# A change to a kernel

A Trainium2 kernel in raw Bass. Each change is traced through the code before it is run; then its result is given, and at the end why.

## The inputs

From the reference program:

~~~python
D_MODEL = 2048
BATCH = 1
SEQ = 256
DEPTH = 2
PLE_DIM = 256
RET_WIDTH = D_MODEL // 2
RET_HEADS = 4
RET_HEAD_DIM = RET_WIDTH // RET_HEADS
RET_CHUNK = 128
RET_ROT_BASE = 10000.0
ATT_HEAD_DIM = 64
ATT_WIDTH = D_MODEL - RET_WIDTH
ATT_HEADS = ATT_WIDTH // ATT_HEAD_DIM
ATT_KV_HEADS = ATT_HEADS // 8
KV_WIDTH = ATT_KV_HEADS * ATT_HEAD_DIM
WINDOW = 128
ROPE_THETA = 10000.0
MIX_WIDTH = RET_WIDTH + ATT_WIDTH
SPLIT_SIZES = [RET_WIDTH, RET_WIDTH, RET_WIDTH, RET_WIDTH, ATT_WIDTH, KV_WIDTH, KV_WIDTH]
IN_WIDTH = sum(SPLIT_SIZES)
SPLIT_POINTS = np.cumsum(SPLIT_SIZES)[:-1].tolist()
D_FF = 5632
CONV_WIDTH = 3
LN_EPS = 1e-5
GN_EPS = 1e-6
DEEPNORM_ALPHA = (2 * DEPTH) ** 0.25
DEEPNORM_BETA = (8 * DEPTH) ** -0.25
kernel_name = "hybrid_retention_swa_sink_deepnorm"
F32 = jnp.float32
~~~

The reference program's inputs, by name, type and shape:

~~~text
x: float32 [1, 256, 2048]
p: float32 [2, 1, 256, 256]
positions: int32 [1, 256]
w_in: float32 [2, 2048, 5376]
w_out: float32 [2, 2048, 2048]
ret_norm_g: float32 [2, 1024]
ret_norm_b: float32 [2, 1024]
attn_sinks: float32 [2, 16]
ln1_g: float32 [2, 2048]
ln1_b: float32 [2, 2048]
w_ffn_up: float32 [2, 2048, 11264]
ffn_conv_w: float32 [2, 3, 11264]
ffn_conv_b: float32 [2, 11264]
w_ffn_down: float32 [2, 5632, 2048]
ln2_g: float32 [2, 2048]
ln2_b: float32 [2, 2048]
w_ple_gate: float32 [2, 2048, 2048]
b_ple_gate: float32 [2, 2048]
w_ple_proj: float32 [2, 256, 2048]
~~~

## The kernel

This version passes the check below. Parts that the changes do not touch are left out, as marked.

~~~python
from contextlib import ExitStack, contextmanager
import numpy as np
import concourse.bass as bass
from concourse import mybir
F32 = mybir.dt.float32
F32R = mybir.dt.float32r
I32 = mybir.dt.int32
ALU = mybir.AluOpType
ACT = mybir.ActivationFunctionType
AX_X = mybir.AxisListType.X
P = 128
D_MODEL, SEQ, DEPTH, PLE_DIM = 2048, 256, 2, 256
D_FF = 5632
M = SEQ // P
KD = D_MODEL // P
RET_HEADS, RET_DIM = 4, 256
RET_WIDTH = RET_HEADS * RET_DIM
ATT_HEADS, ATT_KV, ATT_DIM = 16, 2, 64
ATT_WIDTH = ATT_HEADS * ATT_DIM
RQ, RK, RV, RG, AQ = (n * RET_WIDTH for n in range(5))
AK = AQ + ATT_WIDTH
AV = AK + ATT_KV * ATT_DIM
IN_WIDTH = AV + ATT_KV * ATT_DIM
FREQS = RET_DIM // 2 + ATT_DIM // 2
ALPHA = float((2 * DEPTH) ** 0.25)
LN_EPS, GN_EPS = 1e-5, 1e-6
MASKED = -3.0e38
PANEL = 2048
RAW_SLOTS, SPLIT_SLOTS = 4, 2
BANK = 512
FF_GROUP = 4
FF_GROUPS = D_FF // P // FF_GROUP
KFF = D_FF // P
KV_PANELS = 2
HALF_PANELS = 4
OUT_PANELS = KD
PLE_PANELS = PLE_DIM // P
UP_BODY = 8
GATE_PANELS = KD
KV_AT = 0
IN_AT = KV_AT + KV_PANELS
OUT_AT = IN_AT + AK // 512 * HALF_PANELS
PLE_AT = OUT_AT + OUT_PANELS
GATE_AT = PLE_AT + PLE_PANELS
UP_AT = GATE_AT + GATE_PANELS
DOWN_AT = UP_AT + FF_GROUPS * UP_BODY
PANELS = DOWN_AT + KFF
COPIES = M * (1 + AK // 512)
XT_BANKS = KD // 2
T_BANKS = 2 * XT_BANKS + 1
AQK_BANKS = 5
UNITS = M * ATT_KV * 2
TAPS = 2 * FF_GROUPS
BANKS_MADE = 3 * 7
NORMS = 4
HALVES = [first + n for first in (AQ, RQ, RK, RG, RV) for n in (0, 512)]
STEPS = OUT_AT - IN_AT + 8
AQ_MADE, RQ_MADE, RK_MADE, RG_MADE, RV_MADE = (HALF_PANELS * 2 * n for n in range(1, 6))
AQK_TRANSPOSE = {AQ_MADE + 2: (0, 1), AQ_MADE + 3: (2, 3), AQ_MADE + 4: (4,)}
AQK_PSUM = (4, 5, 6, 7, 6)
UNIT_START = AQ_MADE + 4
SCORES, MAXIMA, EXPONENTIALS, NORMALISE, TRANSPOSE_P, TAKE_P, ATTEND, TAKE_O = 0, 1, 2, 3, 3, 4, 4, 5
RQK_TRANSPOSE = {RG_MADE - 4: (0, 1), RG_MADE - 3: (4, 5), RG_MADE - 2: (2, 3), RG_MADE - 1: (6, 7)}
RET_SCORES = RG_MADE
SILU = RG_MADE + 1
RET_PV = (RG_MADE + 4, RV_MADE)
RQK_ORDER = [n for pair in RQK_TRANSPOSE.values() for n in pair]
RET_PSUM = (2, 3, 6, 7)
def unit(s, stage):
    n, odd = divmod(s - UNIT_START - stage, 2)
    return n if not odd and 0 <= n < UNITS else None
def layered(l, per_layer, n):
    return l * per_layer + n
class Chain:
    def __init__(self, eng, sem):
        self.eng, self.sem, self.base, self.n = eng, sem, 0, 0
    def __call__(self, instruction):
        instruction.then_inc(self.sem, 1)
        self.n += 1
        self.eng.wait_ge(self.sem, self.base + self.n)
    @contextmanager
    def loop(self, count, links):
        base, first = self.base, self.n
        with self.eng.Fori(0, count) as i:
            self.base = base + i * links
            yield i
            assert self.n - first == links, (self.n - first, links)
        self.base, self.n = base, first + count * links
PLE_BANKS = (1, 2, 3, 4, 5, 6, 7, 0)
SCALE = 160
TWO_PI = 6283185307179586476925286766559005768394338798750 * 2 ** SCALE // 10 ** 48
PERIODS = 4096
def angle_parts(value, lowest_bits):
    parts = []
    for bit in lowest_bits:
        unit = 2 ** (SCALE + bit)
        n = (2 * value + unit) // (2 * unit)
        parts.append(float(n) * 2.0 ** bit)
        value -= n * unit
    return parts
COARSE = angle_parts(TWO_PI * PERIODS, (8, 1, -6, -13, -20, -27, -34))
FINE = angle_parts(TWO_PI, (-9, -21, -33))
ROUND = 1.5 * 2.0 ** 23
def build(nc, a, out):
    with ExitStack() as ctx:
        def sb(name, shape, dt=F32):
            return ctx.enter_context(nc.sbuf_tensor(name, shape, dt))
        def sem(name):
            return ctx.enter_context(nc.semaphore(name))
        xt = sb("xt", [P, M, D_MODEL])
# ... lines 111 to 118 left out
        vec = sb("vec", [P, 2, D_MODEL])
# ... lines 120 to 129 left out
        small = sb("small", [P, 96])
# ... lines 131 to 150 left out
        ret_sig = vec[:, 1, :].rearrange("p (m c) -> p m c", m=M)
        ret_rot_a, ret_rot_b = vec[:, 1, 0:512], vec[:, 1, 512:1024]
        ple = scratch[:, 0:4096].rearrange("p (m c) -> p m c", m=M)
        tmp = [scratch[:, 4096:5120], scratch[:, 5120:6144]]
        conv_rows = scratch[:, 4096:4608].rearrange("p (k c) -> p k c", k=4)
        conv = scratch[:, 6144:6144 + 4 * 2 * KFF].rearrange("p (k c) -> p k c", k=4)
        stats = small[:, 0:48].rearrange("p (m s) -> p m s", m=M)
        moments = small[:, 48:52].rearrange("p (m s) -> p m s", m=M)
        rstd = small[:, 52:54]
        ret_moments = small[:, 0:16].rearrange("p (m h s) -> p m h s", m=M, h=RET_HEADS)
        ret_stats = small[:, 16:22]
        ret_rstd = small[:, 24:32].rearrange("p (m h) -> p m h", m=M)
        row_max = [small[:, 54 + 4 * u:58 + 4 * u] for u in range(2)]
        neg_max = [small[:, 62 + 4 * u:66 + 4 * u] for u in range(2)]
        sink_gap = [small[:, 70 + 4 * u:74 + 4 * u] for u in range(2)]
        row_sum = [small[:, 78 + 4 * u:82 + 4 * u] for u in range(2)]
        conv_group = small[:, 0:32].rearrange("p (k h c) -> p k h c", k=4, h=2)
        ps = ctx.enter_context(nc.psum_tensor("ps", [P, 8, BANK], F32))
        raw_arrived = [sem(f"raw_arrived{s}") for s in range(RAW_SLOTS)]
# ... lines 170 to 177 left out
        p_loaded = sem("p_loaded")
        sinks_loaded = sem("sinks_loaded")
        ret_vec_loaded = sem("ret_vec_loaded")
        ln_vec_loaded = sem("ln_vec_loaded")
        ple_vec_loaded = sem("ple_vec_loaded")
        conv_loaded = sem("conv_loaded")
        stored = sem("stored")
        angles_reduced = sem("angles_reduced")
        tables_made = sem("tables_made")
        x_normed = sem("x_normed")
        transposed = sem("transposed")
        xT_hi_done = sem("xT_hi_done")
        xT_lo_done = sem("xT_lo_done")
        proj_copied = sem("proj_copied")
        att_rotated = sem("att_rotated")
        ret_rotated = sem("ret_rotated")
        aqk_transposed = sem("aqk_transposed")
        aqk_copied = sem("aqk_copied")
        rqk_transposed = sem("rqk_transposed")
# ... lines 197 to 215 left out
        ret_silu = sem("ret_silu")
        ret_gains = sem("ret_gains")
        ret_gated = sem("ret_gated")
        ret_transposed = sem("ret_transposed")
        ret_hi = sem("ret_hi")
        ret_lo = sem("ret_lo")
        sums_taken = sem("sums_taken")
        ln_var = sem("ln_var")
        ln_std = sem("ln_std")
        ple_copied = sem("ple_copied")
        conv_transposed = sem("conv_transposed")
        conv_copied = sem("conv_copied")
        conv_begun = sem("conv_begun")
        conv_group_set = sem("conv_group_set")
        gate_conv = sem("gate_conv")
        gate_sigmoid = sem("gate_sigmoid")
        up_taken = sem("up_taken")
        ple_sums = sem("ple_sums")
        ple_sigmoid = sem("ple_sigmoid")
# ... lines 235 to 240 left out
        pool_step = sem("pool_step")
# ... lines 242 to 254 left out
        def stand_alone(eng):
            eng.sem_inc(waits_met, 1)
        block = ctx.enter_context(nc.Block())
        @block.sync
        def _(sp):
            def load(l, at, i, step, src, shape):
                s = at % RAW_SLOTS
                k, w = shape
                sp.wait_ge(panels_split, layered(l, PANELS, at + 1) + i * step)
                stand_alone(sp)
                sp.dma_start(raw[:, s, :].rearrange("p (k w) -> p k w", k=k),
                             src.rearrange("(k p) w -> p k w", p=P)).then_inc(raw_arrived[s], 16)
            sp.dma_start(freq, a["c_freq"].to_broadcast([P, FREQS])).then_inc(freq_loaded, 16)
            for m in range(M):
                sp.dma_start(position[:, m:m + 1],
                             a["positions"][0, m * P:(m + 1) * P].rearrange("(p o) -> p o", o=1)).then_inc(freq_loaded, 16)
            sp.dma_start(ident[:, :], a["c_ident"]).then_inc(ident_loaded, 16)
            for half, loaded in enumerate(x_loaded):
                cols = slice(half * 1024, (half + 1) * 1024)
                sp.dma_start(xt[:, :, cols], a["x"][0, :, cols].rearrange("(m p) c -> p m c", p=P)).then_inc(loaded, 16)
            with sp.Fori(0, DEPTH) as l:
                for n in range(KV_PANELS):
                    load(l, KV_AT + n, 0, 0, a["w_in"][l, n * 1024:(n + 1) * 1024, AK:IN_WIDTH], (8, 256))
                for q, col in enumerate(HALVES):
                    for j in range(HALF_PANELS):
                        load(l, IN_AT + HALF_PANELS * q + j, 0, 0,
                             a["w_in"][l, j * 512:(j + 1) * 512, col:col + 512], (4, 512))
                for n in range(8):
                    row, col = RET_WIDTH + (n % 4) * 256, (n // 4) * 1024
                    load(l, OUT_AT + n, 0, 0, a["w_out"][l, row:row + 256, col:col + 1024], (2, 1024))
                for n in range(8, OUT_PANELS):
                    load(l, OUT_AT + n, 0, 0, a["w_out"][l, (n - 8) * P:(n - 7) * P, :], (1, D_MODEL))
                for n in range(PLE_PANELS):
                    load(l, PLE_AT + n, 0, 0, a["w_ple_proj"][l, n * P:(n + 1) * P, :], (1, D_MODEL))
                for n in range(GATE_PANELS):
                    load(l, GATE_AT + n, 0, 0, a["w_ple_gate"][l, n * P:(n + 1) * P, :], (1, D_MODEL))
                with sp.Fori(0, FF_GROUPS) as i:
                    for j in range(UP_BODY):
                        load(l, UP_AT + j, i, UP_BODY,
                             a["w_ffn_up"][l, (j % 4) * 512:(j % 4 + 1) * 512,
                                           bass.ds(i * 512 + (j // 4) * D_FF, 512)], (4, 512))
                with sp.Fori(0, KFF // 4) as i:
                    for j in range(4):
                        load(l, DOWN_AT + j, i, 4, a["w_ffn_down"][l, bass.ds(i * 512 + j * P, P), :], (1, D_MODEL))
            sp.wait_ge(x_normed, 2 * NORMS * DEPTH + NORMS)
            sp.dma_start(out[0].rearrange("(m p) c -> p m c", p=P), xt[:, :, :]).then_inc(stored, 16)
            sp.wait_ge(stored, 16)
        @block.gpsimd
        def _(pool):
            link = Chain(pool, pool_step)
            for dst, src in ((band, "c_band"), (causal, "c_causal")):
                pool.dma_start(dst[:, :], a[src]).then_inc(consts_loaded, 16)
            pool.dma_start(decay[:, :, :], a["c_decay"]).then_inc(consts_loaded, 16)
            def everywhere(dst, row, signal):
                pool.dma_start(dst, row.to_broadcast([P, row.shape[1]])).then_inc(signal, 16)
            pool.wait_ge(tables_made, 1)
            pool.wait_ge(consts_loaded, 48)
            with link.loop(DEPTH, POOL_LINKS) as l:
                pool.wait_ge(x_normed, layered(l, 2 * NORMS, NORMS))
                stand_alone(pool)
                pool.dma_start(p_tok, a["p"][l, 0].rearrange("(m p) c -> p m c", p=P)).then_inc(p_loaded, 16)
                everywhere(sinks[:, :], a["attn_sinks"][bass.ds(l, 1), :], sinks_loaded)
                everywhere(vec[:, 0, 0:RET_WIDTH], a["ret_norm_g"][bass.ds(l, 1), :], ret_vec_loaded)
                everywhere(vec[:, 0, RET_WIDTH:], a["ret_norm_b"][bass.ds(l, 1), :], ret_vec_loaded)
                for n, first in enumerate((RQ, RK)):
                    pool.wait_ge(proj_copied, layered(l, COPIES, M * (1 + (RQ_MADE, RK_MADE)[n] // HALF_PANELS) + 1))
                    for m in range(M):
                        heads = proj[:, m, first:first + RET_WIDTH]
                        rotate(nc.gpsimd.tensor_tensor, link,
                               heads.rearrange("p (h e f) -> p h e f", e=2, f=RET_DIM // 2), 0, m, ret_rot_a, ret_rot_b)
                        heads = heads.rearrange("p (h c) -> p h c", c=RET_DIM)
                        factors = decay[:, m, RET_HEADS * n:RET_HEADS * (n + 1)].unsqueeze(2)
                        link(nc.gpsimd.tensor_tensor(
                            heads, heads, factors.to_broadcast([P, RET_HEADS, RET_DIM]), ALU.mult))
                    pool.sem_inc(ret_rotated, 1)
                pool.wait_ge(ret_silu, layered(l, 1, 1))
                pool.wait_ge(ret_vec_loaded, layered(l, 32, 32))
                silu = proj[:, :, RG:AQ]
                for dst, v in ((ret_sig, vec[:, 0, RET_WIDTH:]), (silu, vec[:, 0, 0:RET_WIDTH])):
                    link(nc.gpsimd.tensor_tensor(dst, silu, v.unsqueeze(1).to_broadcast([P, M, RET_WIDTH]), ALU.mult))
                pool.sem_inc(ret_gains, 1)
                pool.wait_ge(ret_gated, layered(l, 2, 2))
                stand_alone(pool)
                everywhere(vec[:, 1, :], a["ln1_g"][bass.ds(l, 1), :], ln_vec_loaded)
                everywhere(vec[:, 0, :], a["ln1_b"][bass.ds(l, 1), :], ln_vec_loaded)
                for k in range(3):
                    pool.dma_start(conv_rows[0:2 * KFF, k, :],
                                   a["ffn_conv_w"][l, k].rearrange("(c f) -> c f", f=P)).then_inc(conv_loaded, 16)
                pool.dma_start(conv_rows[0:2 * KFF, 3, :],
                               a["ffn_conv_b"][l].rearrange("(c f) -> c f", f=P)).then_inc(conv_loaded, 16)
                pool.wait_ge(x_normed, layered(l, 2 * NORMS, 2 * NORMS))
                stand_alone(pool)
                everywhere(vec[:, 0, :], a["b_ple_gate"][bass.ds(l, 1), :], ple_vec_loaded)
                everywhere(vec[:, 1, :], a["ln2_g"][bass.ds(l, 1), :], ln_vec_loaded)
                pool.wait_ge(ple_sums, layered(l, 4, 4))
                stand_alone(pool)
                everywhere(vec[:, 0, :], a["ln2_b"][bass.ds(l, 1), :], ln_vec_loaded)
        @block.scalar
        def _(act):
            link = Chain(act, act_step)
            def split(l, at, i=0, step=0):
                act.wait_ge(raw_arrived[at % RAW_SLOTS],
                            (layered(l, PANELS // RAW_SLOTS, at // RAW_SLOTS + 1) + i * (step // RAW_SLOTS)) * 16)
                act.wait_ge(panels_used, layered(l, PANELS, at + 1) + i * step)
                nc.scalar.copy(w_hi[:, at % SPLIT_SLOTS, :], raw[:, at % RAW_SLOTS, :]).then_inc(hi_split, 1)
            def used(l, n):
                return layered(l, PANELS, n + SPLIT_SLOTS)
            def take_transposed(l, first, banks=range(XT_BANKS)):
                for b in banks:
                    act.wait_ge(transposed, layered(l, T_BANKS, first + b + 1))
                    nc.scalar.copy(xT_hi[:, 2 * b:2 * b + 2, :].rearrange("p k t -> p (k t)"),
                                   ps[:, b, :]).then_inc(xT_hi_done, 1)
            def norm_root(l, first):
                for m in range(M):
                    act.wait_ge(ln_var, layered(l, 2 * M, first + m + 1))
                    nc.scalar.activation(rstd[:, m:m + 1], rstd[:, m:m + 1], ACT.Sqrt).then_inc(ln_std, 1)
            act.sem_inc(proj_copied, 1)
            act.wait_ge(angles_reduced, 2)
            nc.scalar.activation(sine[:, :, :], angle, ACT.Sin)
            nc.scalar.activation(cosine[:, :, :], fine_k, ACT.Sin).then_inc(tables_made, 1)
            with link.loop(DEPTH, 0) as l:
                take_transposed(l, 0, range(4))
                split(l, KV_AT)
                split(l, KV_AT + 1)
                take_transposed(l, 0, range(4, XT_BANKS))
                act.wait_ge(transposed, layered(l, T_BANKS, XT_BANKS + 1))
                nc.scalar.copy(pT_hi[:, :, :].rearrange("p k t -> p (k t)"), ps[:, 2, :]).then_inc(xT_hi_done, 1)
                split(l, IN_AT)
                act.wait_ge(panels_used, used(l, IN_AT))
                for m in range(M):
                    nc.scalar.copy(proj[:, m, AK:IN_WIDTH], ps[:, m, 0:256]).then_inc(proj_copied, 1)
                def take_half(q):
                    for m in range(M):
                        nc.scalar.copy(proj[:, m, HALVES[q]:HALVES[q] + 512],
                                       ps[:, 2 - 2 * (q % 2) + m, :]).then_inc(proj_copied, 1)
                def take_aqk(n):
                    act.wait_ge(aqk_transposed, layered(l, AQK_BANKS, n + 1))
                    dst = akT if n == 0 else aqT[:, 2 * n - 2:2 * n]
                    nc.scalar.copy(dst.rearrange("p c t -> p (c t)"), ps[:, AQK_PSUM[n], :]).then_inc(aqk_copied, 1)
                def exponentials(n):
                    u, keys = n % 2, P * (1 + n // 4)
                    act.wait_ge(max_done, layered(l, UNITS, n + 1))
                    for h in range(4):
                        nc.scalar.activation(probs[u][:, h, 0:keys], probs[u][:, h, 0:keys], ACT.Exp,
                                             bias=neg_max[u][:, h:h + 1], accum_out=row_sum[u][:, h:h + 1])
                    nc.scalar.activation(sink_gap[u], sink_gap[u], ACT.Exp).then_inc(exp_done, 1)
                def take_probsT(n):
                    u, keys = n % 2, P * (1 + n // 4)
                    act.wait_ge(probsT_done, layered(l, UNITS, n + 1))
                    for b in range(2):
                        nc.scalar.copy(
                            probsT[u][:, 2 * b:2 * b + 2, 0:keys],
                            ps[:, 6 + b, :].rearrange("p (h k) -> p h k", h=2)[:, :, 0:keys]).then_inc(probsT_copied, 1)
                def take_attention(n):
                    m, quad = n // 4, n % 4
                    act.wait_ge(att_done, layered(l, UNITS, n + 1))
                    nc.scalar.copy(attT[:, 2 * quad:2 * quad + 2, m, :],
                                   ps[:, 6, 0:256].rearrange("p (c t) -> p c t", c=2)).then_inc(att_copied, 1)
                def take_rqk(n):
                    act.wait_ge(rqk_transposed, layered(l, 8, RQK_ORDER.index(n) + 1))
                    dst = rqT[:, 2 * n:2 * n + 2] if n < 4 else rkT[:, 2 * n - 8:2 * n - 6]
                    nc.scalar.copy(dst.rearrange("p c t -> p (c t)"), ps[:, 4 + n % 2, :]).then_inc(rqk_copied, 1)
                def take_cross_scores(h):
                    act.wait_ge(ret_scores_done, layered(l, RET_HEADS, h + 1))
                    nc.scalar.copy(scoresT[h][:, 256:384], ps[:, 6 + h % 2, 256:384]).then_inc(ret_cross_copied, 1)
                def take_retention(h):
                    act.wait_ge(ret_done, layered(l, RET_HEADS, h + 1))
                    nc.scalar.copy(ret_y[:, :, h * 256:(h + 1) * 256],
                                   ps[:, 4 + h, :].rearrange("p (m c) -> p m c", m=M)).then_inc(ret_copied, 1)
                def ret_root(pair):
                    act.wait_ge(ret_var, layered(l, 2, pair + 1))
                    r = ret_rstd[:, :, 2 * pair:2 * pair + 2]
                    nc.scalar.activation(r, r, ACT.Sqrt).then_inc(ret_std, 1)
                def take_ret_transposed(pair):
                    for b in (2 * pair, 2 * pair + 1):
                        act.wait_ge(ret_transposed, layered(l, 4, b + 1))
                        nc.scalar.copy(xT_hi[:, 2 * b:2 * b + 2, :].rearrange("p k t -> p (k t)"),
                                       ps[:, RET_PSUM[b], :]).then_inc(ret_hi, 1)
                def split_attention(j):
                    act.wait_ge(panels_used, used(l, OUT_AT - (j < 2)))
                    act.wait_ge(att_copied, layered(l, UNITS, UNITS))
                    nc.scalar.copy(xT_hi[:, 8 + 2 * j:10 + 2 * j, :].rearrange("p c (m t) -> p c m t", m=M),
                                   attT[:, 2 * j:2 * j + 2, :, :]).then_inc(att_hi, 1)
# ... lines 438 to 512 left out
                def down_step(j, i):
                    split(l, DOWN_AT + j, i, 4)
                    act.wait_ge(panels_used, used(l, DOWN_AT + j - 3) + i * 4)
                    nc.scalar.copy(xT_hi[:, j % 4, :], work[:, bass.ds(i * (4 * SEQ) + j * SEQ, SEQ)]).then_inc(g_hi, 1)
# ... lines 517 to 534 left out
        def _(dve):
            link = Chain(dve, dve_step)
            tt, ts, stt = nc.vector.tensor_tensor, nc.vector.tensor_scalar, nc.vector.scalar_tensor_tensor
            def used(l, n):
                return layered(l, PANELS, n + SPLIT_SLOTS)
            def split(l, at, i=0, step=0):
                dve.wait_ge(hi_split, layered(l, PANELS, at + 1) + i * step)
                tt(w_lo[:, at % SPLIT_SLOTS, :], raw[:, at % RAW_SLOTS, :],
                   w_hi[:, at % SPLIT_SLOTS, :].bitcast(F32), ALU.subtract).then_inc(panels_split, 1)
            def take_transposed(l, first, banks=range(XT_BANKS)):
                for b in banks:
                    dve.wait_ge(xT_hi_done, layered(l, T_BANKS, first + b + 1))
                    tt(xT_lo[:, 2 * b:2 * b + 2, :].rearrange("p k t -> p (k t)"), ps[:, b, :],
                       xT_hi[:, 2 * b:2 * b + 2, :].rearrange("p k t -> p (k t)").bitcast(F32),
                       ALU.subtract).then_inc(xT_lo_done, 1)
            def bank_made(l, products, stage, b):
                if b < 7:
                    dve.wait_ge(banks_made, layered(l, BANKS_MADE, 7 * stage + b + 1))
                else:
                    dve.wait_ge(panels_used, used(l, products))
            def add_and_norm(l, products, stage, factor, norm, between=lambda: None):
                for b in range(8):
                    bank_made(l, products, stage, b)
                    part = xt[:, b // 4, (b % 4) * BANK:(b % 4 + 1) * BANK]
                    stt(part, part, factor, ps[:, b, :], ALU.mult, ALU.add).then_inc(sums_taken, 1)
                for m in range(M):
                    if m == 1:
                        between()
                    dve.wait_ge(sums_taken, layered(l, 16, 8 * norm + 4 * m + 4))
                    for n in range(4):
                        last = nc.vector.bn_stats(stats[:, m, 6 * n:6 * n + 6], xt[:, m, n * BANK:(n + 1) * BANK])
                    link(last)
                    stand_alone(dve)
                    link(nc.vector.bn_aggr(moments[:, m, :], stats[:, m, :]))
                    ts(rstd[:, m:m + 1], moments[:, m, 1:2], LN_EPS, None, ALU.add).then_inc(ln_var, 1)
                for m in range(M):
                    dve.wait_ge(ln_std, layered(l, 2 * M, norm * M + m + 1))
                    link(nc.vector.reciprocal(rstd[:, m:m + 1], rstd[:, m:m + 1]))
                dve.wait_ge(ln_vec_loaded, layered(l, 64, 32 * (1 + norm)))
                for part in range(NORMS):
                    m, cols = part % M, slice(part // M * 1024, part // M * 1024 + 1024)
                    x = xt[:, m, cols]
                    link(stt(x, x, moments[:, m, 0:1], vec[:, 1, cols], ALU.subtract, ALU.mult))
                    stt(x, x, rstd[:, m:m + 1], vec[:, 0, cols], ALU.mult, ALU.add).then_inc(x_normed, 1)
            dve.sem_inc(panels_split, RAW_SLOTS)
            dve.sem_inc(gate_conv, 1)
            dve.sem_inc(up_taken, 1)
            dve.sem_inc(x_normed, NORMS)
            dve.wait_ge(freq_loaded, 16 * (M + 1))
            link(nc.vector.tensor_copy(position_f[:, :], position[:, :]))
            for m in range(M):
                last = ts(angle[:, m, :], freq, position_f[:, m:m + 1], None, ALU.mult)
            link(last)
            def turns(dst, src, turn):
                link(ts(dst, src, 1.0 / turn, ROUND, ALU.mult, ALU.add))
                link(ts(dst, dst, ROUND, None, ALU.subtract))
            def less(k, part):
                link(stt(angle, k, -part, angle, ALU.mult, ALU.add))
            turns(coarse_k, angle, 2.0 * np.pi * PERIODS)
# ... lines 594 to 596 left out
            turns(fine_k, fine_k, 2.0 * np.pi)
            for k, part in ((fine_k, FINE[0]), (coarse_k, COARSE[3]), (fine_k, FINE[1]), (coarse_k, COARSE[4]),
                            (fine_k, FINE[2]), (coarse_k, COARSE[5]), (coarse_k, COARSE[6])):
                less(k, part)
            pi = float(np.nextafter(np.float32(np.pi), np.float32(0)))
            link(ts(angle, angle, pi, -pi, ALU.min, ALU.max))
            link(stt(fine_k, angle, -1.0, angle, ALU.mult, ALU.max))
            ts(fine_k, fine_k, -1.0, float(np.pi / 2), ALU.mult, ALU.add).then_inc(angles_reduced, 2)
            with link.loop(DEPTH, LINKS) as l:
                take_transposed(l, 0, range(4))
                split(l, KV_AT)
                split(l, KV_AT + 1)
                take_transposed(l, 0, range(4, XT_BANKS))
                dve.wait_ge(xT_hi_done, layered(l, T_BANKS, XT_BANKS + 1))
                tt(pT_lo[:, :, :].rearrange("p k t -> p (k t)"), ps[:, 2, :],
                   pT_hi[:, :, :].rearrange("p k t -> p (k t)").bitcast(F32), ALU.subtract).then_inc(xT_lo_done, 1)
                split(l, IN_AT)
                def rotate_attention(m):
                    dve.wait_ge(proj_copied, layered(l, COPIES, M * (1 + AQ_MADE // HALF_PANELS) + 1))
                    rotate(tt, link, proj[:, m, AQ:AV].rearrange("p (h e f) -> p h e f", e=2, f=ATT_DIM // 2),
                           RET_DIM // 2, m, rot_a, rot_b)
                    for kv in range(ATT_KV):
                        k = proj[:, m, AK + kv * ATT_DIM:AK + (kv + 1) * ATT_DIM]
                        last = nc.vector.tensor_copy(k_twice[:, m, kv, :, :],
                                                     k.unsqueeze(1).to_broadcast([P, 2, ATT_DIM]))
                    link(last)
                    dve.sem_inc(att_rotated, 1)
                def maxima(n):
                    u, quad, keys = n % 2, n % 4, P * (1 + n // 4)
                    mask = (band[:, P:] if n < 4 else band[:, :]).unsqueeze(1).to_broadcast([P, 2, keys])
                    dve.wait_ge(scores_done, layered(l, UNITS, n + 1))
                    if n >= 2:
                        dve.wait_ge(probsT_done, layered(l, UNITS, n - 1))
                    for e in range(2):
                        scores = ps[:, 4 + e, :].rearrange("p (c k) -> p c k", c=2)[:, :, 0:keys]
# ... lines 632 to 637 left out
                    ts(neg_max[u], row_max[u], -1.0, None, ALU.mult)
                    tt(sink_gap[u], sink, row_max[u], ALU.subtract).then_inc(max_done, 1)
                def normalise(n):
                    u, keys = n % 2, P * (1 + n // 4)
                    dve.wait_ge(exp_done, layered(l, UNITS, n + 1))
                    link(tt(row_sum[u], row_sum[u], sink_gap[u], ALU.add))
                    link(nc.vector.reciprocal(row_sum[u], row_sum[u]))
                    p = probs[u][:, :, 0:keys]
                    tt(p, p, row_sum[u].unsqueeze(2).to_broadcast([P, 4, keys]), ALU.mult).then_inc(probs_done, 1)
                def mask_scores(h):
                    dve.wait_ge(ret_cross_copied, layered(l, RET_HEADS, h + 1))
                    tt(scoresT[h][:, 0:256].rearrange("p (b t) -> p b t", b=2),
                       ps[:, 6 + h % 2, 0:256].rearrange("p (b t) -> p b t", b=2),
                       causal[:, :].unsqueeze(1).to_broadcast([P, 2, P]), ALU.mult).then_inc(ret_scores_masked, 1)
                def ret_statistics(pair):
                    for h in (2 * pair, 2 * pair + 1):
                        dve.wait_ge(ret_copied, layered(l, RET_HEADS, h + 1))
                        for m in range(M):
                            link(nc.vector.bn_stats(ret_stats, ret_y[:, m, h * RET_DIM:(h + 1) * RET_DIM]))
                            stand_alone(dve)
                            link(nc.vector.bn_aggr(ret_moments[:, m, h, :], ret_stats))
                    heads = slice(2 * pair, 2 * pair + 2)
                    ts(ret_rstd[:, :, heads], ret_moments[:, :, heads, 1], GN_EPS, None, ALU.add).then_inc(ret_var, 1)
                def ret_normalise(pair):
                    dve.wait_ge(ret_std, layered(l, 2, pair + 1))
                    r = ret_rstd[:, :, 2 * pair:2 * pair + 2]
                    link(nc.vector.reciprocal(r, r))
                    for m in range(M):
                        for h in (2 * pair, 2 * pair + 1):
                            y = ret_y[:, m, h * RET_DIM:(h + 1) * RET_DIM]
                            last = ts(y, y, ret_moments[:, m, h, 0:1], ret_rstd[:, m, h:h + 1], ALU.subtract, ALU.mult)
                    link(last)
                def ret_gate(pair):
                    dve.wait_ge(ret_gains, layered(l, 1, 1))
                    cols = slice(512 * pair, 512 * pair + 512)
                    y = ret_y[:, :, cols]
                    link(tt(y, y, proj[:, :, RG:AQ][:, :, cols], ALU.mult))
                    tt(y, y, ret_sig[:, :, cols], ALU.add).then_inc(ret_gated, 1)
                def take_ret_transposed(pair):
                    for b in (2 * pair, 2 * pair + 1):
                        dve.wait_ge(ret_hi, layered(l, 4, b + 1))
                        tt(xT_lo[:, 2 * b:2 * b + 2, :].rearrange("p k t -> p (k t)"), ps[:, RET_PSUM[b], :],
                           xT_hi[:, 2 * b:2 * b + 2, :].rearrange("p k t -> p (k t)").bitcast(F32),
                           ALU.subtract).then_inc(ret_lo, 1)
                def split_attention(j):
                    dve.wait_ge(att_hi, layered(l, 4, j + 1))
                    part = xT_hi[:, 8 + 2 * j:10 + 2 * j, :].rearrange("p c (m t) -> p c m t", m=M)
                    tt(xT_lo[:, 8 + 2 * j:10 + 2 * j, :].rearrange("p c (m t) -> p c m t", m=M),
                       attT[:, 2 * j:2 * j + 2, :, :], part.bitcast(F32), ALU.subtract).then_inc(att_lo, 1)
                dve.wait_ge(tables_made, 1)
                dve.wait_ge(consts_loaded, 48)
                dve.wait_ge(sinks_loaded, layered(l, 16, 16))
                for s in range(STEPS):
# ... lines 691 to 701 left out
                    if s == SILU + 1:
                        dve.wait_ge(ret_sigmoid, layered(l, 1, 1))
                        g = proj[:, :, RG:AQ]
                        tt(g, g, ret_sig, ALU.mult).then_inc(ret_silu, 1)
                    for pair in range(2):
                        if s == RET_PV[pair] + 1:
                            ret_statistics(pair)
                        if s == RET_PV[pair] + 2:
                            ret_normalise(pair)
                            ret_gate(pair)
                    if s in (RV_MADE - 1, RV_MADE):
                        for j in (2 * (s - RV_MADE + 1), 2 * (s - RV_MADE + 1) + 1):
                            split_attention(j)
                    if s == RV_MADE + 2:
                        take_ret_transposed(0)
                for n in range(8, OUT_PANELS):
                    split(l, OUT_AT + n + 1)
                add_and_norm(l, PLE_AT, 0, ALPHA, 0, lambda: split(l, PLE_AT + 1))
                take_transposed(l, XT_BANKS + 1, range(4))
                split(l, GATE_AT)
                take_transposed(l, XT_BANKS + 1, range(4, XT_BANKS))
                for n in range(GATE_PANELS):
                    split(l, GATE_AT + n + 1)
                def set_taps(half, i):
                    link(nc.vector.tensor_copy(conv_group[:, :, half, :],
                                               conv[:, :, bass.ds(i * FF_GROUP + half * KFF, FF_GROUP)]))
                    dve.sem_inc(conv_group_set, 1)
                def convolve(half, p, i):
                    group = work[:, bass.ds(i * (FF_GROUP * SEQ), FF_GROUP * SEQ)]
                    if p < 2:
                        dve.wait_ge(conv_begun, layered(l, 4 * FF_GROUPS, 2 * half + p + 1) + i * 4)
                        for back in (1, 2):
                            for c in (2 * p, 2 * p + 1):
# ... lines 735 to 743 left out
                    elif p == 2:
                        if half == 0:
                            dve.wait_ge(gate_sigmoid, layered(l, FF_GROUPS, 1) + i)
                        link(tt(group, group, tmp[half], ALU.mult))
                    else:
# ... lines 749 to 752 left out
                def finish_ple(n):
                    m, cols = n // 2, slice((n % 2) * 1024, (n % 2 + 1) * 1024)
                    dve.wait_ge(ple_sigmoid, layered(l, 4, n + 1))
                    link(tt(ple[:, m, cols], ple[:, m, cols], gate_sums[:, n, :], ALU.mult))
                    link(stt(xt[:, m, cols], xt[:, m, cols], ALPHA, ple[:, m, cols], ALU.mult, ALU.add))
                for n in range(4):
                    cols = slice((n % 2) * 1024, (n % 2 + 1) * 1024)
                    bank_made(l, UP_AT, 1, 2 * n + 1)
                    tt(gate_sums[:, n, :].rearrange("p (b c) -> p b c", b=2), ps[:, 2 * n:2 * n + 2, :],
                       vec[:, 0, cols].rearrange("p (b c) -> p b c", b=2), ALU.add).then_inc(ple_sums, 1)
                for n in range(4):
                    split(l, UP_AT + n + 1)
# ... lines 765 to 770 left out
                def down_step(j, i):
                    split(l, DOWN_AT + j, i, 4)
                    dve.wait_ge(g_hi, layered(l, KFF, j + 1) + i * 4)
                    tt(xT_lo[:, j % 4, :], work[:, bass.ds(i * (4 * SEQ) + j * SEQ, SEQ)],
                       xT_hi[:, j % 4, :].bitcast(F32), ALU.subtract).then_inc(g_split, 1)
# ... lines 776 to 796 left out
        def _(pe):
            mm = nc.tensor.matmul
            def panel(l, at, i, step, products, show=False):
                pe.wait_ge(panels_split, layered(l, PANELS, at + 1 + RAW_SLOTS) + i * step)
                for at_product, (bank, hi, lo, x_hi, x_lo, first, last, flip, wait) in enumerate(products):
                    if wait:
                        pe.wait_ge(*wait)
# ... lines 804 to 810 left out
                done.then_inc(panels_used, 1)
            def tokens_by_columns(s, k_chunks, width, x_slots, banks, first, last, xh=xT_hi, xl=xT_lo,
                                  order=None, waits={}):
                order = order or [(m, n) for m in range(M) for n in range((width + BANK - 1) // BANK)]
                found = []
                for k in range(k_chunks):
                    for m, n in order:
                        lo, hi = k * width + n * BANK, k * width + min(width, (n + 1) * BANK)
                        x = (slice(None), x_slots[k], slice(m * P, (m + 1) * P))
                        found.append((banks(m, n)[:, 0:hi - lo], w_hi[:, s, lo:hi], w_lo[:, s, lo:hi], xh[x], xl[x],
                                      first and k == 0, last and k == k_chunks - 1, False, waits.get((m, n))))
                return found
            def transpose(dst, src):
                return nc.tensor.transpose(dst, src, ident[:, :])
            def transpose_x(l, norm, banks=range(XT_BANKS)):
                for b in banks:
                    if b % 4 == 0:
                        pe.wait_ge(x_normed, layered(l, 2 * NORMS, NORMS * norm + (b // 4 + 1) * M))
                    if norm == 1:
                        pe.wait_ge(ple_copied, layered(l, 8, PLE_BANKS.index(b) + 1))
                    for k in (2 * b, 2 * b + 1):
                        for m in range(M):
                            col = (k % 2) * SEQ + m * P
                            last = transpose(ps[:, b, col:col + P], xt[:, m, k * P:(k + 1) * P])
                    last.then_inc(transposed, 1)
            def wide(l, at, slot, first, last, i=0, step=0, xh=xT_hi, xl=xT_lo, order=None, waits={}, show=False):
                panel(l, at, i, step,
                      tokens_by_columns(at % SPLIT_SLOTS, 1, D_MODEL, [slot], lambda m, n: ps[:, 4 * m + n, :],
                                        first, last, xh, xl, order, waits), show)
            pe.sem_inc(panels_used, SPLIT_SLOTS)
            pe.wait_ge(ident_loaded, 16)
            for loaded in x_loaded:
                pe.wait_ge(loaded, 16)
            with pe.Fori(0, DEPTH) as l:
                def project_kv(n):
                    pe.wait_ge(xT_lo_done, layered(l, T_BANKS, 4 if n == 0 else XT_BANKS + 1))
                    panel(l, KV_AT + n, 0, 0,
                          tokens_by_columns((KV_AT + n) % SPLIT_SLOTS, 8, 256, range(8 * n, 8 * n + 8),
                                            lambda m, n: ps[:, m, :], n == 0, n == 1))
# ... lines 850 to 858 left out
                def transpose_aqk(n):
                    pe.wait_ge(att_rotated, layered(l, M, M))
                    if n == 4:
                        pe.wait_ge(aqk_copied, layered(l, AQK_BANKS, 3))
                    for c in range(2):
                        for m in range(M):
                            src = k_twice[:, m, c, :, :].rearrange("p e d -> p (e d)") if n == 0 else \
                                proj[:, m, AQ + (2 * n - 2 + c) * P:AQ + (2 * n - 1 + c) * P]
                            last = transpose(ps[:, AQK_PSUM[n], c * SEQ + m * P:c * SEQ + (m + 1) * P], src)
                    last.then_inc(aqk_transposed, 1)
# ... lines 869 to 924 left out
                def ret_attend(h, v_made):
                    pe.wait_ge(proj_copied, layered(l, COPIES, M * (1 + v_made // HALF_PANELS) + 1))
                    pe.wait_ge(ret_scores_masked, layered(l, RET_HEADS, h + 1 if h < 2 else RET_HEADS))
                    s, cols = scoresT[h], slice(RV + h * RET_DIM, RV + (h + 1) * RET_DIM)
                    y = ps[:, 4 + h, :].rearrange("p (m c) -> p m c", m=M)
                    mm(y[:, 0, :], s[:, 0:P], proj[:, 0, cols], start=True, stop=True)
                    mm(y[:, 1, :], s[:, 2 * P:3 * P], proj[:, 0, cols], start=True, stop=False)
                    mm(y[:, 1, :], s[:, P:2 * P], proj[:, 1, cols], start=False, stop=True).then_inc(ret_done, 1)
# ... lines 933 to 998 left out
                transpose_x(l, 1)
                waits = {(b // 4, b % 4): (xT_lo_done, layered(l, T_BANKS, XT_BANKS + 2 + b)) for b in range(XT_BANKS)}
                for n in range(GATE_PANELS):
                    wide(l, GATE_AT + n, n, n == 0, n == GATE_PANELS - 1, waits=waits if n == 0 else {}, show=True)
                with pe.Fori(0, FF_GROUPS) as i:
                    for half in range(2):
                        pe.wait_ge(ple_sums, layered(l, 4, half + 1))
                        pe.wait_ge((gate_conv, up_taken)[half], layered(l, FF_GROUPS, 1) + i)
                        for j in range(4):
                            at = UP_AT + 4 * half + j
# ... lines 1009 to 1019 left out
                order = [(1, n) for n in range(4)] + [(0, n) for n in range(4)]
                waits = {(0, 0): (gate_conv, layered(l, FF_GROUPS, FF_GROUPS + 1)),
                         (0, 2): (up_taken, layered(l, FF_GROUPS, FF_GROUPS + 1))}
                def down(j, i, first=False, last=False, order=None, waits={}):
                    pe.wait_ge(g_split, layered(l, KFF, j + 1) + i * 4)
                    wide(l, DOWN_AT + j, j, first, last, i=i, step=4, order=order, waits=waits, show=True)
                down(0, 0, first=True, order=order, waits=waits)
                for j in range(1, 4):
                    down(j, 0)
                with pe.Fori(1, KFF // 4 - 1) as i:
                    for j in range(4):
                        down(j, i)
                for j in range(4):
                    down(j, KFF // 4 - 1, last=j == 3)
UP_LINKS = 2 * (2 * 2 + 1 + 1)
LINKS = M * 4 + UNITS * 5 + 2 * RET_HEADS * M + 6 + 2 * (3 * M + NORMS) + 1 + 8 + FF_GROUPS * UP_LINKS - 1
POOL_LINKS = 2 * M * 4 + 2
def constants():
    f = np.float32
    ret = f(1.0) / np.power(f(10000.0), np.linspace(0.0, 1.0, RET_DIM // 2, dtype=f))
    att = np.power(f(10000.0), -np.arange(0, ATT_DIM, 2, dtype=f) / f(ATT_DIM))
    i = np.arange(P)
    later = i[:, None] >= i[None, :]
    band = np.where(np.concatenate([~later, later], 1), 0.0, MASKED)
    gamma = np.log1p(-np.exp2(-5.0 - np.arange(RET_HEADS)))
    t = (np.arange(SEQ) - SEQ // 2)[:, None]
    decay = np.concatenate([np.exp(gamma * t), np.exp(-gamma * t) * RET_DIM ** -0.5], 1)
    return {
        "c_freq": np.concatenate([ret, att])[None, :].astype(f),
        "c_ident": np.eye(P, dtype=f),
        "c_band": band.astype(f),
        "c_causal": (i[:, None] <= i[None, :]).astype(f),
        "c_decay": np.ascontiguousarray(decay.reshape(M, P, 2 * RET_HEADS).transpose(1, 0, 2)).astype(f),
    }
def kernel(**inputs):
# ... lines 1055 to 1058 left out
    for name, value in [*inputs.items(), *constants().items()]:
        value = np.ascontiguousarray(value)
        arrays[f"in_{name}"] = value
        aps[name] = nc.dram_tensor(f"in_{name}", value.shape, mybir.dt.from_np(value.dtype), kind="ExternalInput").ap()
    out = nc.dram_tensor("out_x", (1, SEQ, D_MODEL), F32, kind="ExternalOutput").ap()
# ... lines 1064 to 1067 left out
~~~

## The check

Each version is built for the chip and then run in the instruction-level simulator with its race detector on. The run must end, and the outputs must be finite and agree with the reference within bounds. A version can fail by a data race, a semaphore race, a deadlock, NaN or inf, wrong values, a read of memory that it has not written, or a refusal by the build. The simulator fills memory that was never written with NaN and refuses most reads of bytes that still belong to an earlier tile.

## Change 1, to the kernel above

~~~diff
--- before.py
+++ after.py
@@ -52,7 +52,6 @@
 UNITS = M * ATT_KV * 2
 TAPS = 2 * FF_GROUPS
 BANKS_MADE = 3 * 7
-NORMS = 4
 HALVES = [first + n for first in (AQ, RQ, RK, RG, RV) for n in (0, 512)]
 STEPS = OUT_AT - IN_AT + 8
 AQ_MADE, RQ_MADE, RK_MADE, RG_MADE, RV_MADE = (HALF_PANELS * 2 * n for n in range(1, 6))
@@ -157,6 +156,7 @@
         stats = small[:, 0:48].rearrange("p (m s) -> p m s", m=M)
         moments = small[:, 48:52].rearrange("p (m s) -> p m s", m=M)
         rstd = small[:, 52:54]
+        mean_off = small[:, 86:88]
         ret_moments = small[:, 0:16].rearrange("p (m h s) -> p m h s", m=M, h=RET_HEADS)
         ret_stats = small[:, 16:22]
         ret_rstd = small[:, 24:32].rearrange("p (m h) -> p m h", m=M)
@@ -184,7 +184,7 @@
         stored = sem("stored")
         angles_reduced = sem("angles_reduced")
         tables_made = sem("tables_made")
-        x_normed = sem("x_normed")
+        x_normed = [sem(f"x_normed{half}") for half in range(2)]
         transposed = sem("transposed")
         xT_hi_done = sem("xT_hi_done")
         xT_lo_done = sem("xT_lo_done")
@@ -222,6 +222,8 @@
         sums_taken = sem("sums_taken")
         ln_var = sem("ln_var")
         ln_std = sem("ln_std")
+        ln_ready = sem("ln_ready")
+        ln_centred = sem("ln_centred")
         ple_copied = sem("ple_copied")
         conv_transposed = sem("conv_transposed")
         conv_copied = sem("conv_copied")
@@ -296,9 +298,12 @@
                 with sp.Fori(0, KFF // 4) as i:
                     for j in range(4):
                         load(l, DOWN_AT + j, i, 4, a["w_ffn_down"][l, bass.ds(i * 512 + j * P, P), :], (1, D_MODEL))
-            sp.wait_ge(x_normed, 2 * NORMS * DEPTH + NORMS)
-            sp.dma_start(out[0].rearrange("(m p) c -> p m c", p=P), xt[:, :, :]).then_inc(stored, 16)
-            sp.wait_ge(stored, 16)
+            for half in range(2):
+                for m in range(M):
+                    cols = slice(half * 1024, half * 1024 + 1024)
+                    sp.wait_ge(x_normed[half], 2 * M * DEPTH + m + 1)
+                    sp.dma_start(out[0, m * P:(m + 1) * P, cols], xt[:, m, cols]).then_inc(stored, 16)
+            sp.wait_ge(stored, 16 * 2 * M)
         @block.gpsimd
         def _(pool):
             link = Chain(pool, pool_step)
@@ -307,10 +312,18 @@
             pool.dma_start(decay[:, :, :], a["c_decay"]).then_inc(consts_loaded, 16)
             def everywhere(dst, row, signal):
                 pool.dma_start(dst, row.to_broadcast([P, row.shape[1]])).then_inc(signal, 16)
+            def normalise_second(l, norm):
+                pool.wait_ge(ln_vec_loaded, layered(l, 64, 32 * (1 + norm)))
+                for m in range(M):
+                    pool.wait_ge(ln_centred, layered(l, 2 * M, norm * M + m + 1))
+                    x = xt[:, m, 1024:]
+                    link(nc.gpsimd.tensor_tensor(x, x, vec[:, 1, 1024:], ALU.mult))
+                    nc.gpsimd.tensor_tensor(x, x, vec[:, 0, 1024:], ALU.add).then_inc(x_normed[1], 1)
+            pool.sem_inc(x_normed[1], M)
             pool.wait_ge(tables_made, 1)
             pool.wait_ge(consts_loaded, 48)
             with link.loop(DEPTH, POOL_LINKS) as l:
-                pool.wait_ge(x_normed, layered(l, 2 * NORMS, NORMS))
+                pool.wait_ge(x_normed[0], layered(l, 2 * M, M))
                 stand_alone(pool)
                 pool.dma_start(p_tok, a["p"][l, 0].rearrange("(m p) c -> p m c", p=P)).then_inc(p_loaded, 16)
                 everywhere(sinks[:, :], a["attn_sinks"][bass.ds(l, 1), :], sinks_loaded)
@@ -342,13 +355,15 @@
                                    a["ffn_conv_w"][l, k].rearrange("(c f) -> c f", f=P)).then_inc(conv_loaded, 16)
                 pool.dma_start(conv_rows[0:2 * KFF, 3, :],
                                a["ffn_conv_b"][l].rearrange("(c f) -> c f", f=P)).then_inc(conv_loaded, 16)
-                pool.wait_ge(x_normed, layered(l, 2 * NORMS, 2 * NORMS))
+                normalise_second(l, 0)
+                pool.wait_ge(x_normed[0], layered(l, 2 * M, 2 * M))
                 stand_alone(pool)
                 everywhere(vec[:, 0, :], a["b_ple_gate"][bass.ds(l, 1), :], ple_vec_loaded)
                 everywhere(vec[:, 1, :], a["ln2_g"][bass.ds(l, 1), :], ln_vec_loaded)
                 pool.wait_ge(ple_sums, layered(l, 4, 4))
                 stand_alone(pool)
                 everywhere(vec[:, 0, :], a["ln2_b"][bass.ds(l, 1), :], ln_vec_loaded)
+                normalise_second(l, 1)
         @block.scalar
         def _(act):
             link = Chain(act, act_step)
@@ -368,13 +383,17 @@
                 for m in range(M):
                     act.wait_ge(ln_var, layered(l, 2 * M, first + m + 1))
                     nc.scalar.activation(rstd[:, m:m + 1], rstd[:, m:m + 1], ACT.Sqrt).then_inc(ln_std, 1)
+                for m in range(M):
+                    act.wait_ge(ln_ready, layered(l, 2 * M, first + m + 1))
+                    nc.scalar.activation(xt[:, m, 1024:], xt[:, m, 1024:], ACT.Identity,
+                                         bias=mean_off[:, m:m + 1], scale=rstd[:, m:m + 1]).then_inc(ln_centred, 1)
             act.sem_inc(proj_copied, 1)
             act.wait_ge(angles_reduced, 2)
             nc.scalar.activation(sine[:, :, :], angle, ACT.Sin)
             nc.scalar.activation(cosine[:, :, :], fine_k, ACT.Sin).then_inc(tables_made, 1)
             with link.loop(DEPTH, 0) as l:
+                split(l, KV_AT)
                 take_transposed(l, 0, range(4))
-                split(l, KV_AT)
                 split(l, KV_AT + 1)
                 take_transposed(l, 0, range(4, XT_BANKS))
                 act.wait_ge(transposed, layered(l, T_BANKS, XT_BANKS + 1))
@@ -552,14 +571,16 @@
                     dve.wait_ge(banks_made, layered(l, BANKS_MADE, 7 * stage + b + 1))
                 else:
                     dve.wait_ge(panels_used, used(l, products))
-            def add_and_norm(l, products, stage, factor, norm, between=lambda: None):
+            def add_and_norm(l, products, stage, factor, norm, splits=()):
                 for b in range(8):
+                    if b == 2 and splits:
+                        split(l, splits[0])
                     bank_made(l, products, stage, b)
                     part = xt[:, b // 4, (b % 4) * BANK:(b % 4 + 1) * BANK]
                     stt(part, part, factor, ps[:, b, :], ALU.mult, ALU.add).then_inc(sums_taken, 1)
                 for m in range(M):
-                    if m == 1:
-                        between()
+                    if m == 1 and splits:
+                        split(l, splits[1])
                     dve.wait_ge(sums_taken, layered(l, 16, 8 * norm + 4 * m + 4))
                     for n in range(4):
                         last = nc.vector.bn_stats(stats[:, m, 6 * n:6 * n + 6], xt[:, m, n * BANK:(n + 1) * BANK])
@@ -570,16 +591,17 @@
                 for m in range(M):
                     dve.wait_ge(ln_std, layered(l, 2 * M, norm * M + m + 1))
                     link(nc.vector.reciprocal(rstd[:, m:m + 1], rstd[:, m:m + 1]))
+                    stt(mean_off[:, m:m + 1], moments[:, m, 0:1], -1.0, rstd[:, m:m + 1],
+                        ALU.mult, ALU.mult).then_inc(ln_ready, 1)
                 dve.wait_ge(ln_vec_loaded, layered(l, 64, 32 * (1 + norm)))
-                for part in range(NORMS):
-                    m, cols = part % M, slice(part // M * 1024, part // M * 1024 + 1024)
-                    x = xt[:, m, cols]
-                    link(stt(x, x, moments[:, m, 0:1], vec[:, 1, cols], ALU.subtract, ALU.mult))
-                    stt(x, x, rstd[:, m:m + 1], vec[:, 0, cols], ALU.mult, ALU.add).then_inc(x_normed, 1)
+                for m in range(M):
+                    x = xt[:, m, 0:1024]
+                    link(stt(x, x, moments[:, m, 0:1], vec[:, 1, 0:1024], ALU.subtract, ALU.mult))
+                    stt(x, x, rstd[:, m:m + 1], vec[:, 0, 0:1024], ALU.mult, ALU.add).then_inc(x_normed[0], 1)
             dve.sem_inc(panels_split, RAW_SLOTS)
             dve.sem_inc(gate_conv, 1)
             dve.sem_inc(up_taken, 1)
-            dve.sem_inc(x_normed, NORMS)
+            dve.sem_inc(x_normed[0], M)
             dve.wait_ge(freq_loaded, 16 * (M + 1))
             link(nc.vector.tensor_copy(position_f[:, :], position[:, :]))
             for m in range(M):
@@ -603,10 +625,10 @@
             link(stt(fine_k, angle, -1.0, angle, ALU.mult, ALU.max))
             ts(fine_k, fine_k, -1.0, float(np.pi / 2), ALU.mult, ALU.add).then_inc(angles_reduced, 2)
             with link.loop(DEPTH, LINKS) as l:
+                split(l, KV_AT)
                 take_transposed(l, 0, range(4))
-                split(l, KV_AT)
+                take_transposed(l, 0, range(4, XT_BANKS))
                 split(l, KV_AT + 1)
-                take_transposed(l, 0, range(4, XT_BANKS))
                 dve.wait_ge(xT_hi_done, layered(l, T_BANKS, XT_BANKS + 1))
                 tt(pT_lo[:, :, :].rearrange("p k t -> p (k t)"), ps[:, 2, :],
                    pT_hi[:, :, :].rearrange("p k t -> p (k t)").bitcast(F32), ALU.subtract).then_inc(xT_lo_done, 1)
@@ -714,9 +736,9 @@
                             split_attention(j)
                     if s == RV_MADE + 2:
                         take_ret_transposed(0)
-                for n in range(8, OUT_PANELS):
+                for n in range(8, OUT_PANELS - 1):
                     split(l, OUT_AT + n + 1)
-                add_and_norm(l, PLE_AT, 0, ALPHA, 0, lambda: split(l, PLE_AT + 1))
+                add_and_norm(l, PLE_AT, 0, ALPHA, 0, (PLE_AT, PLE_AT + 1))
                 take_transposed(l, XT_BANKS + 1, range(4))
                 split(l, GATE_AT)
                 take_transposed(l, XT_BANKS + 1, range(4, XT_BANKS))
@@ -825,7 +847,7 @@
             def transpose_x(l, norm, banks=range(XT_BANKS)):
                 for b in banks:
                     if b % 4 == 0:
-                        pe.wait_ge(x_normed, layered(l, 2 * NORMS, NORMS * norm + (b // 4 + 1) * M))
+                        pe.wait_ge(x_normed[b // 4], layered(l, 2 * M, M * (norm + 1)))
                     if norm == 1:
                         pe.wait_ge(ple_copied, layered(l, 8, PLE_BANKS.index(b) + 1))
                     for k in (2 * b, 2 * b + 1):
@@ -1032,8 +1054,8 @@
                 for j in range(4):
                     down(j, KFF // 4 - 1, last=j == 3)
 UP_LINKS = 2 * (2 * 2 + 1 + 1)
-LINKS = M * 4 + UNITS * 5 + 2 * RET_HEADS * M + 6 + 2 * (3 * M + NORMS) + 1 + 8 + FF_GROUPS * UP_LINKS - 1
-POOL_LINKS = 2 * M * 4 + 2
+LINKS = M * 4 + UNITS * 5 + 2 * RET_HEADS * M + 6 + 2 * 4 * M + 1 + 8 + FF_GROUPS * UP_LINKS - 1
+POOL_LINKS = 2 * M * 4 + 2 + 2 * M
 def constants():
     f = np.float32
     ret = f(1.0) / np.power(f(10000.0), np.linspace(0.0, 1.0, RET_DIM // 2, dtype=f))
~~~

### Trace

1. The diff, hunk by hunk.
 - `NORMS` goes. `mean_off = small[:, 86:88]` is new.
 - `x_normed` becomes two semaphores, one per column half. `ln_ready` and `ln_centred` are new.
 - SP stores the output in four DMAs, each behind `x_normed[half]`.
 - Pool gains `normalise_second`: gamma and beta on `xt[:, m, 1024:]`, called for both norms. Two waits become `x_normed[0]`.
 - ACT's `norm_root` gains an Identity activation on `xt[:, m, 1024:]`.
 - ACT and DVE reorder the KV splits at the layer start.
 - `add_and_norm` takes `splits`, makes `mean_off`, and normalises only columns 0:1024. The split of `PLE_AT` moves into it.
 - PE's `transpose_x` waits on `x_normed[b // 4]`.
 - `LINKS` and `POOL_LINKS` change.

2. Does `mean_off` overlap a printed neighbour? `row_sum` for u=1 is 82:86 and `small` has 96 columns, so 86:88 is clear of every printed view. Lines 131 to 150 are left out and are not guessed at.

3. Semaphore totals. `x_normed[0]` receives M=2 at the start from DVE, then 2 per norm. That is 2, 4, 6 over layer 0 and 10 at the end. The output waits are `2*M*DEPTH + m + 1` = 9 and 10. `x_normed[1]` gets the same counts from Pool. `transpose_x` waits for `4l + 2*(norm+1)`: 2 and 4 in layer 0, 6 and 8 in layer 1. `stored` reaches 64 = 16·2·2. All are reachable, and each semaphore has one incrementing engine.

4. Link counts. Per norm, DVE links bn_stats, bn_aggr, reciprocal and the first stt, each M times: 4M, so 16 for two norms, which is `2 * 4 * M`. Pool links one multiply per m and norm, so 2M more. Both assertions hold on the printed lines.

5. Can the layer-start reorder deadlock? ACT now runs split 0, banks 0–3, split 1, banks 4–7. DVE runs split 0, banks 0–3, banks 4–7, split 1. ACT's split 1 needs `raw_arrived` and `panels_used >= 208l + 2`, the previous layer's 208 panels plus the two seeded counts. It needs no DVE split of the current layer. DVE's bank 4 needs `xT_hi_done` 5, which follows ACT's split 1. PE's `project_kv(0)` needs split 0 and four `xT_lo_done`, both now early. There is no cycle on the printed lines; 850 to 858 are left out.

6. Can the moved `PLE_AT` split stall? The loop now ends at `OUT_AT + 15`, which PE's last OUT panel needs. DVE then takes banks 0 and 1 and waits for `hi_split` of `PLE_AT`. ACT's split there needs `panels_used >= PLE_AT + 1`, satisfied once panel `OUT_AT + 14` is used. Splits stay in panel order, so the `panels_split` counts keep their meaning. ACT's surrounding lines 438 to 512 are left out.

7. Arithmetic of the second half. `mean_off` is `(mean * -1) * rstd`; ACT gives `rstd*x - mean*rstd`; Pool multiplies by `vec[:, 1]` (gamma) and adds `vec[:, 0]` (beta). The first-half formula is the same function. The reciprocal is linked before `mean_off` reads `rstd`, and `ln_ready` rides on the stt that writes `mean_off`. Scale and bias as per-partition pointers are allowed on ScalarE, and Pool touches only SBUF here.

8. Does DVE touch the second half before Pool has finished? `finish_ple` waits for `ple_sigmoid`. Its gate sums come from gate products, whose xT comes from transposes behind `x_normed[1]` with target 4 in layer 0. That orders Pool's writes before DVE's update. In the next layer, `transpose_x(l, 0)` waits for 6 in the same way, and the OUT products follow it. These accesses are ordered, and so are ACT's reads of `rstd` and `mean_off` before the next norm rewrites them.

9. Are the vec rows loaded when used? `normalise_second` and DVE both wait for `ln_vec_loaded` 32 or 64 per layer. The third increment, from ln2_g, is issued only after `x_normed[0]` has reached `4l + 4`, by which point DVE has passed its wait for 32; Pool has passed its own in program order. The counts cannot be met by the wrong DMA.

10. Who protects vec from being overwritten after use? Previously DVE alone read it for the norm, and `pool.wait_ge(x_normed, ...2 * NORMS)` covered all four parts. Now Pool reads `vec[:, 0, 1024:]` in `nc.gpsimd.tensor_tensor(x, x, vec[:, 0, 1024:], ALU.add).then_inc(x_normed[1], 1)`. This is not a `link`, so Pool does not wait for it. For m=0, the next `link` waits for a later Pool instruction; every core finishes its share of the earlier add first. For m=1 nothing follows: after the call come `pool.wait_ge(x_normed[0], ...)`, `stand_alone(pool)` and the DMA of `b_ple_gate` into `vec[:, 0, :]`.

11. Does any of those three lines order the m=1 add? `x_normed[0]` is incremented only by DVE for columns 0:1024, so it says nothing about Pool's add. `stand_alone` is `sem_inc(waits_met, 1)`, a sequencer operation with no wait; the Trainium skill (PSUM page) warns that such an increment waits for dispatch, not completion. Is Pool's queue order enough? The Trainium skill (GPSIMD reference) states that completion gates whatever waits on the instruction's semaphore and does not hold back the next Pool instruction, and that the eight cores are not held together. Descriptors come from a pair of Q7 cores, and no wait here shows that all eight cores have finished reading their partitions of vec when the DMA is issued. No printed wait on `x_normed[1]` exists on Pool.

12. Is the overlap likely in time? DVE's first half is four 1024-column ops at about 1.1 to 1.2 µs. Pool's four adds and multiplies run at roughly half that rate and start after ACT. The `x_normed[0]` wait will usually be met before the m=1 add ends, so the DMA is issued behind an add still in flight. DMA latency of about a microsecond may hide it in values, but it is not an order.

13. The second site. After `normalise_second(l, 1)` the loop returns and waits for `x_normed[0]`, then loads `ret_norm_b` into `vec[:, 0, RET_WIDTH:]`, the same columns 1024:2048. The m=1 add of norm 1 is unordered with that write as well. ln2_g into `vec[:, 1, :]` is safe: the multiplies that read it are linked.

14. Weighing. Counts, links, reorders and numerics hold on the printed lines. The open access is Pool's last beta add reading `vec[:, 0, 1024:]` against the following DMA into it, first met in layer 0 after norm 0. A race detector that treats a DMA as asynchronous to its issuing engine's compute is expected to report it. The remaining doubt is whether Pool's queue order is counted as enough for this write after read. The forecast is a data race.

Verdict before the run: it fails with a data race (chance of passing: 33 in 100).

### Result

The version failed with a data race.

~~~text
RaceCondition: Single-core race (core 0)
WRITE(vec) without proper synchronization with prior op READ(vec) which is Pool instruction #52, but this WRITE is only synchronized with Pool instructions through #51. The current op is SDMA packets on SWDGE queue 0 (qPoolDynamic) engines 0,1,2,3,4,5,6,7,8,9,10,11,12,13,14,15 (#13 on engine 0).
Prior Instruction I-1070 :  PL TensorTensor wait:S[pool_step]>=R[Pool_tmp_1067] out=[dt.float32@xt_set+3072:[[4096, 128], [1, 1024]]] in=[dt.float32@xt_set+3072:[[4096, 128], [1, 1024]], dt.float32@vec_set+1024:[[4096, 128], [1, 1024]]] op=AluOpType.add  update:S[x_normed1]++1
Current Instruction I-1075 :  PL DMACopy out=[dt.float32@vec_set:[[4096, 128], [1, 2048]], R64[Pool_bcreg0_lo:Pool_bcreg0_hi]] in=[dt.float32@in_b_ple_gate_set:R[Pool_tmp_1028][[0, 128], [1, 2048]], R64[Pool_bcreg0_lo:Pool_bcreg0_hi]] queue=qPoolDynamic mode=Copy oob_is_err=True cce_op=AluOpType.bypass single_packet=False ant_dge_precooked=False  update:S[ple_vec_loaded]+=16
Prior Instruction Traceback:
  File
~~~

## Trying a fix

Steps 10 and 11 found it: Pool #52 (I-1070) is the m=1 beta add that increments `x_normed1`, and I-1075 is the `b_ple_gate` DMA, ordered only through #51. Pool must wait on `x_normed[1]` there and at step 13's loop-head site.

~~~diff
--- before.py
+++ after.py
@@ -325,4 +325,5 @@
             with link.loop(DEPTH, POOL_LINKS) as l:
                 pool.wait_ge(x_normed[0], layered(l, 2 * M, M))
+                pool.wait_ge(x_normed[1], layered(l, 2 * M, M))
                 stand_alone(pool)
                 pool.dma_start(p_tok, a["p"][l, 0].rearrange("(m p) c -> p m c", p=P)).then_inc(p_loaded, 16)
@@ -358,4 +359,5 @@
                 normalise_second(l, 0)
                 pool.wait_ge(x_normed[0], layered(l, 2 * M, 2 * M))
+                pool.wait_ge(x_normed[1], layered(l, 2 * M, 2 * M))
                 stand_alone(pool)
                 everywhere(vec[:, 0, :], a["b_ple_gate"][bass.ds(l, 1), :], ple_vec_loaded)
~~~

Pool seeds `x_normed[1]` with 2 and adds 2 per norm, so the waits ask for 4l + 2 and 4l + 4, exactly the counts after the preceding adds. Both adds are already issued, so no deadlock follows, and `POOL_LINKS` is unchanged. The remaining risk is a later fault the first one hid, such as a left-out `small` view over `mean_off` or the reordered splits against left-out lines. A pass is likely. Chance of passing: 85 in 100.

The patched version passed the check.

The patch cures the fault; the patched version was not run on a chip. The loop-head hunk was not tested alone. It also holds `p_tok`, `sinks` and `ret_norm_g`, though of the destinations whose place is printed just that of `ret_norm_b` overwrites what the add reads; where `p_tok` and `sinks` lie is in left-out lines. "Pool must wait on `x_normed[1]`" is too strong: passing the add to `link`, with `pool.sem_inc(x_normed[1], 1)` after it and `POOL_LINKS` raised to match, would also order it by the code, though this was not run. "Both adds are already issued" fails at layer 0's loop head, where the seed meets the wait.

## Why change 1 failed

In the kernel before the change DVE did every layer-norm read of `vec`, and `pool.wait_ge(x_normed, layered(l, 2 * NORMS, 2 * NORMS))` covered all four parts. The nearest statement in the Trainium skill (GPSIMD reference) is that completion gates whatever waits on an instruction's semaphore, and does not hold back the next Pool instruction; here no wait that covers the m=1 add, and no explicit drain, stood between it and the `b_ple_gate` DMA. Whether a chip is exposed as well was not run.

The trace in hindsight. The forecast of a data race was right. Steps 10 and 11 decided it and hold.

The failing run settles step 14's doubt: queue order on Pool is not counted as enough for this write after read. Step 13's second site, `ret_norm_b` into `vec[:, 0, RET_WIDTH:]`, was not reported by that run; the patched version orders it with the loop-top wait. Steps 2, 5 and 6 rested partly on left-out lines and said so, and the patched version raised nothing there. Step 12's timing is an estimate, not run.

To carry over. When part of a computation moves to another engine, check every later write over its operands: it must be ordered after the completion of each engine's reads of those bytes, and for a DMA that includes the reads of the engine that issues it.
